# A change to a kernel

A Trainium2 kernel in raw Bass. Each change is traced through the code before it is run; then its result is given, and at the end why.

## The inputs

From the reference program:

~~~python
D_MODEL = 1024
BATCH = 1
SEQ = 512
DEPTH = 1
CHUNK = 64
EPS = 1e-6
D_CONV = D_MODEL
CONV_K = 31
SSM_EXPAND = 2
D_INNER = SSM_EXPAND * D_MODEL
SSM_HEADDIM = 64
SSM_HEADS = D_INNER // SSM_HEADDIM
SSM_GROUPS = 4
SSM_HPG = SSM_HEADS // SSM_GROUPS
SSM_STATE = 128
SSM_CONV_K = 4
N_BRANCHES = 2
IN_GLU = 2 * D_CONV
IN_Z = D_INNER
IN_XBC = D_INNER + 2 * SSM_GROUPS * SSM_STATE
IN_DT = SSM_HEADS
IN_GATE = N_BRANCHES * D_MODEL
D_IN_PROJ = IN_GLU + IN_Z + IN_XBC + IN_DT + IN_GATE
MOE_GROUPS = 8
MOE_EXPERTS_PER_GROUP = 8
N_EXPERTS = MOE_GROUPS * MOE_EXPERTS_PER_GROUP
MOE_TOP_K = 2
D_FF_EXPERT = D_MODEL // 2
MOE_BLOCK = 128
DEPTH_2 = 2
HEAD_DIM = 64
SB_HEADS = 8
SB_WIDTH = SB_HEADS * HEAD_DIM
NSA_HEADS = 8
NSA_KV_HEADS = 2
NSA_GROUP = NSA_HEADS // NSA_KV_HEADS
NSA_WIDTH = NSA_HEADS * HEAD_DIM
NSA_KV_WIDTH = NSA_KV_HEADS * HEAD_DIM
NSA_BRANCHES = 3
CMP_LEN = 32
CMP_STRIDE = 16
CMP_HIDDEN = 256
SEL_BLOCK = 64
SEL_TOP_N = 8
WINDOW = 512
def setup_inputs(seed=0):
    out = dict(first_inputs(seed))
    for name, value in second_inputs(seed + 1).items():
        if name != "x":
            out[name + "_2"] = value
    return out
def setup_inputs(seed=0):
    import zlib
    import numpy as np
    out = dict(_drawn_inputs(seed))
    spreads = {}
    factors = {'b_ada': 2.82,
     'norm1_g': 8.0,
     'cv_dw_b': 8.0,
     'cv_ln_g': 8.0,
     'cv_ln_b': 8.0,
     'ssm_conv_b': 8.0,
     'd_skip': 16.03,
     'ssm_norm_g': 8.0,
     'norm2_g': 6.066,
     'b_grp': 8.0,
     'b_er': 8.0,
     'norm_g_2': 5.763,
     'q_norm_g_2': 8.0,
     'k_norm_g_2': 8.0,
     'cmp_pe_2': 3.986,
     'cmp_b1_2': 8.0}
    for name, (base, spread) in spreads.items():
        noise = np.random.default_rng([zlib.crc32(name.encode()), seed]).standard_normal(out[name].shape)
        drawn = base * np.exp(spread * noise) if base else spread * noise
        out[name] = jnp.asarray(drawn.astype(out[name].dtype))
    for name, factor in factors.items():
        out[name] = (out[name] * factor).astype(out[name].dtype)
    return out
~~~

## The kernel

This version passes the check below. Parts that the changes do not touch are left out, as marked.

~~~python
import itertools
import math
from contextlib import ExitStack
import concourse.bass as bass
from concourse import mybir
F32 = mybir.dt.float32
I32 = mybir.dt.int32
U32 = mybir.dt.uint32
ALU = mybir.AluOpType
ACT = mybir.ActivationFunctionType
AX_X = mybir.AxisListType.X
P = 128
T = 512
NT = T // P
D = 1024
KD = D // P
EPS = 1e-6
CONV_K, SSM_K = 31, 4
D_INNER, HEADS, HD, GROUPS, STATE = 2048, 32, 64, 4, 128
KI = D_INNER // P
HPG = HEADS // GROUPS
XBC = D_INNER + 2 * GROUPS * STATE
KX = XBC // P
W_GLU, W_Z = 0, 2 * D
W_XBC = W_Z + D_INNER
W_DT = W_XBC + XBC
W_GATE = W_DT + HEADS
NEXP, NGRP, EPG, FF, TOPK = 64, 8, 8, 512, 2
NASG = T * TOPK
WIN = 32
LAYERS, SBH, NH, KVH = 2, 8, 8, 2
CMP_LEN, CMP_STRIDE, CMP_HID = 32, 16, 256
NCMP = (T - CMP_LEN) // CMP_STRIDE + 1
SCALE = HD ** -0.5
OFF = {0: 512, 2: 896, 1: 1024}
OFFW = {i: P * (NT - 1 - i) for i in OFF}
# ... lines 37 to 43 stand in the diff
LAST_BANKS = (0, 7, 1, 3, 4, 5, 6, 2)
C_BADA, C_N1, C_DWB, C_LNG, C_LNB, C_N2, C_FIN, C_NG2, C_C = 0, 48, 56, 64, 72, 80, 88, 96, 112
C_SCB, C_SNG, C_CB1, C_SCW, C_DWW = 120, 144, 160, 168, 264
AFTER = {}
for _kinds in (
    (("xbc_product", 24), ("glu_product", 16), ("z_product", 16), ("cvout_product", 2)),
    (("vec_turned", 6), ("x_turned", 8), ("xs_turned", 16), ("n2_turned", 8), ("out_turned", 8)),
    (("cols_ready", 2), ("silu_c_ready", 2), ("a_exp", 1), ("dt_soft", 3), ("cums_copied", 2), ("gexp", 4), ("eexp", 1), ("sines", 3)),
    (("mod_ready", 1), ("dt_sum", 1), ("ad_ready", 1), ("mod_rest", 1), ("wrg_ready", 1), ("rcol_ready", 1), ("gmax_ready", 1), ("ediff_ready", 1), ("cnt_ready", 1), ("windows_ready", 1), ("tab_ready", 1), ("angles_ready", 1)),
    (("n1_scaled", 8), ("yn_ready", 16), ("v_scaled", 8), ("x2_ready", 8)),
):
    _n = 0
    for _kind, _count in _kinds:
        AFTER[_kind] = _n
        _n += _count
X_FIRST, X_SECOND = 3, 6
def x_turned(k):
    return k + 1 if k < X_FIRST else AFTER["x_turned"] + k + 1
R_BIAS, R_LOGITS, R_TOKENS, R_COUNT, R_POS, R_TABLE = range(1, 7)
class Chain:
    def __init__(self, eng, sem):
        self.eng, self.sem, self.n, self.base = eng, sem, 0, 0
    def link(self, ins):
        ins.then_inc(self.sem, 1)
        self.n += 1
        self.eng.wait_ge(self.sem, self.base + self.n)
def build(nc, a, out):
    ctx = ExitStack()
    with ctx:
        sems = {}
        def S(name):
            if name not in sems:
                sems[name] = ctx.enter_context(nc.semaphore(name))
            return sems[name]
        def sb(name, cols, dt=F32):
            return ctx.enter_context(nc.sbuf_tensor(name, [P, cols], dt))
        PS = ctx.enter_context(nc.psum_tensor("PS", [P, 8, 512], F32))
        PSF = PS[:, :, :].rearrange("p b n -> p (b n)")
        NSLOT = 3
        ring = sb("ring", NSLOT * SLAB)
        xT_ = sb("xT", KD * T)
        nT_ = sb("nT", KD * T)
        S0 = sb("S0", 8192)
        S1 = sb("S1", 8448)
        TAIL = sb("TAIL", 10752)
        SQ_ = sb("SQ", 2 * T)
        RSTD = sb("RSTD", T)
        COL = sb("COL", 512)
        PECOL = sb("PECOL", 64)
        HG = sb("HG", 8)
        MOD = sb("MOD", 64)
        EPSC = sb("EPSC", 2)
        ident, ones = sb("ident", P), sb("ones", P)
        tri = sb("tri", 512)
        below = sb("below", P)
        above = sb("above", P)
        ntri = sb("ntri", P)
        nones = sb("nones", P)
        bd64 = sb("bd64", P)
        fold = sb("fold", WIN)
        DT_, AD_, LS = sb("DT", P), sb("AD", P), sb("LS", 2 * P)
        DTB, ALG = sb("DTB", HEADS), sb("ALG", HEADS)
        DSK = sb("DSK", KI)
        WDT_ = sb("WDT", KD * HEADS)
        def v3(ap, n):
            return ap.rearrange("p (a b) -> p a b", b=n)
        xT, nT, SQ = v3(xT_[:, :], T), v3(nT_[:, :], T), v3(SQ_[:, :], T)
        S2, S3 = TAIL[:, 0:4096], TAIL[:, 4096:8192]
        RR = TAIL[:, 9472:10752]
        X0 = v3(S0[:, 0:4096], D)
        VEC = v3(TAIL[:, 4096:4096 + 768], P)
        SCP = v3(S1[:, 8192:8448], 32)
        ROW = v3(TAIL[:, 5120:5120 + 1024], T)
        XP = v3(TAIL[:, 4096:4096 + 3 * 516], 516)
        CA = v3(TAIL[:, 6144:6144 + 1024], T)
        DTG = TAIL[:, 7168:7680]
        ADAP = TAIL[:, 7168:7680]
        XS = v3(S0[:, :], T)
        XD = v3(S1[:, 0:8192], D_INNER)
        BC = v3(S2, T)
# ... lines 124 to 203 left out
        for s_ in range(ADA0):
            ADA_AT[s_] = len(slabs)
            slabs.append((cols(w_ada, 0, ADA0 * 512, r0=2 * P * s_, rows=2 * P), "ada_rows", s_ + 1))
# ... lines 207 to 246 left out
        N2R = v3(TAIL[:, 0:4096], D)
        s1w = [4352]
        def small(n, dt=F32):
            ap = S1[:, s1w[0]:s1w[0] + n]
            s1w[0] += n
            return ap if dt == F32 else ap.bitcast(dt)
        WR = v3(small(KD * 72), 72)
        WRG, LGT = v3(small(KD * 72), 72), small(T)
        BRC, RCOL = small(72), small(NT)
        LG = v3(small(288), 72)
        EV, EI = v3(small(32), 8), v3(small(32, U32), 8)
        NM, GSUM, GEX, ESEL = small(4), small(4), v3(small(32), 8), v3(small(32), 8)
        GM, GFIRST, GEQ, GSC = small(4), small(4), v3(small(32), 8), v3(small(32), 8)
        EIF, OHG = v3(small(8), 2), v3(small(32), 8)
        SELP = small(256).rearrange("p (t e g) -> p t e g", t=NT, e=EPG)
        XE, DEN = small(4), small(4)
        EG = small(8)
        A0, CNT = small(512).rearrange("p (k t e) -> p k t e", k=2, e=NEXP), v3(small(256), NEXP)
        PP = small(512).rearrange("p (k t e) -> p k t e", k=2, e=NEXP)
        IOI, IOF, IOM, REV = small(64, I32), small(64), small(64), small(8)
        THR, TOTC, NWC, CMPT = small(16), small(1), small(1), small(16)
        TAB = sb("TAB", 3 * NEXP, I32)
        IOTW, PCW = S1[:, 4096:4128], S1[:, 4128:4129]
        PW, PWT = S1[:, 4160:4192], S1[:, 4192:4224]
        SLOTS, WTS = PW[:, 0:8], PW[:, 8:16].rearrange("p (k t) -> p k t", k=2)
        ROWS = TAIL[:, 4096:6144].rearrange("p (q t) -> p q t", q=4)
        XW = v3(TAIL[:, 6144:6400], WIN)
        HS, HR, HT = TAIL[:, 6400:6528], TAIL[:, 6528:6656], TAIL[:, 6656:6784]
        EQ, OH = TAIL[:, 6784:7040], v3(TAIL[:, 7040:7168], WIN)
        YO, WT, WT0 = TAIL[:, 7168:7424], TAIL[:, 7424:7936], SQ_[:, 0:512]
        E0 = None
        NSLAB1 = 38
        RING_AT = (1, 2, 0)
        def expert_pair(b):
            return (ring[:, 0:2 * SLAB] if b == 0 else S0[:, :]).rearrange("p (s k n) -> p s k n", s=2, n=FF)
        def expert_slot(b, j):
            if b == 0:
                return slot(NSLAB1 + RING_AT[j])
            return S1[:, 0:SLAB] if j == 2 else S0[:, SLAB * j:SLAB * (j + 1)]
        def expert_landed(eng, b, j, m):
            if b == 0:
                i = NSLAB1 + RING_AT[j]
                eng.wait_ge(S(f"slab{i % NSLOT}_landed"), 16 * (i // NSLOT + 1) + 16 * m)
            else:
                eng.wait_ge(S(f"row{j}_landed"), ROWS_LANDED + 16 * m + 16)
        def table(eng, row, e, lo, hi):
            return eng.value_load(TAB[0:1, bass.ds(NEXP * row + e, 1)], min_val=lo, max_val=hi)
        ROW_NWIN, ROW_BEFORE, ROW_END = range(3)
        MAXW = NEXP + NASG // WIN
        TABLES_DVE, TABLES_ACT = 8, 10
        def window_count(eng):
            return table(eng, ROW_END, NEXP - 1, NEXP, MAXW)
        def sp_moe(sp):
            def load(b, j, e):
                w = [a["w1"], a["w3"], a["w2"]][j][0]
                src = w[bass.ds(e, 1)].rearrange("o (p k) n -> (o p) (k n)", p=P)
                dst = expert_slot(b, j)
                sem = S(f"slab{(NSLAB1 + RING_AT[j]) % NSLOT}_landed") if b == 0 else S(f"row{j}_landed")
                sp.dma_start(dst, src).then_inc(sem, 16)
            for n, j in enumerate((2, 0, 1)):
                _, sem, value = slabs[NSLAB1 - NSLOT + n]
                sp.wait_ge(S(sem), value)
                if n == 0:
                    sp.dma_start(WR[:, :, 0:NGRP], cols(a["w_grp"][0], 0, NGRP)).then_inc(S("router_landed"), 16)
                    sp.dma_start(WR[:, :, NGRP:72], cols(a["w_er"][0], 0, NEXP)).then_inc(S("router_landed"), 16)
                load(0, j, 0)
                if n == 0:
                    sp.wait_ge(S("mix2_ready"), KD)
                    load(1, 0, 1)
                    load(1, 2, 1)
            load(1, 1, 1)
            sp.wait_ge(S("slots_turned"), 1)
            by_block = slots_d.rearrange("c (b i) -> b c i", i=WIN)
            for b in range(NT):
                sp.dma_start(by_block[b], PWT[WIN * b:WIN * b + 16, :]).then_inc(S("slots_moved"), 16)
            sp.wait_ge(S("slots_moved"), 16 * NT)
            sp.dma_start(TAIL[:, 4096:6144], slots_d.rearrange("c t -> (c t)").rearrange("(o n) -> o n", o=1).to_broadcast([P, 2048])) \
                .then_inc(S("slots_moved"), 16)
            sp.wait_ge(S("vector_milestone"), AFTER["tab_ready"] + 1)
            with sp.Fori(1, NEXP // 2) as m:
# ... lines 327 to 334 stand in the diff
            sp_second(sp)
        def pool_moe(pool):
            pool.wait_ge(S("mix2_ready"), KD)
            pool.wait_ge(S("fp"), 7 * (SSMP + 7))
            pool.wait_ge(S("vector_milestone"), AFTER["mod_rest"] + 1)
            pool.dma_start(shift_d.rearrange("(c p) -> p c", p=P), MOD[:, 24:32], allow_slow_non_contiguous=True) \
                .then_inc(S("shift_moved"), 16)
            pool.wait_ge(S("shift_moved"), 16)
            pool.dma_start(SHIFT, shift_d.rearrange("(p c) -> p c", c=KD)).then_inc(S("shift_moved"), 16)
            pool_masks(pool)
            pool.iota(IOI, [[1, NEXP]], base=0, channel_multiplier=0).then_inc(S("iota_ready"), 1)
            for k in range(KD - 2):
                pool.wait_ge(S("h_ready"), k + 1)
                pool.tensor_scalar(nT[:, k, :], xT[:, k, :], MOD[:, 32 + k:33 + k], None, ALU.mult).then_inc(S("n2_ready"), 1)
            pool.wait_ge(S("h_ready"), KD)
            pool.memset(YO, 0.0).then_inc(S("yo_act"), 1)
            pool.memset(WT, 0.0).then_inc(S("wt_ready"), 1)
            pool.wait_ge(S("rstd_used"), 3)
            pool.dma_start(POSI, a["positions_2"].to_broadcast([P, T])).then_inc(S("pos_landed"), 16)
            for j in range(4):
                pool.dma_start(PCOL[32 * j:32 * j + 32, :], a["inv_freq"].rearrange("(f o) -> f o", o=1)) \
                    .then_inc(S("pos_landed"), 16)
            pool_second(pool)
        def pe_moe(pe, mm, stats):
            pe.wait_ge(S("logits_copied"), 1)
            for t in range(NT):
                m = pe.transpose(PS[:, 3, 72 * t:72 * t + 72], LGT[0:72, P * t:P * t + P], ident[0:72, 0:72])
            m.then_inc(S("router_product"), 1)
            for n in range(8):
                t, half = n // 2, n % 2
                if n >= 3:
                    pe.wait_ge(S("n2_rows"), n - 2)
                else:
                    pe.wait_ge(S("h_ready"), KD)
                    pe.wait_ge(S("n2_ready"), KD)
                for k in range(4):
                    m = pe.transpose(PS[:, n % 3, P * k:P * k + P], nT[:, 4 * half + k, P * t:P * t + P], ident[:, :])
                m.then_inc(S("transposed"), 1)
            def place(o, l, r, start, stop=False):
                return pe.matmul(o, l, r, start=start, stop=stop, skip_group_check=True)
            pe.wait_ge(S("vector_milestone"), AFTER["cnt_ready"] + 1)
            for t in range(NT):
                m = mm(PS[0:NEXP, 4, 0:1], CNT[:, t, :], ones[:, 0:1], t == 0, t == NT - 1)
            m.then_inc(S("router_product"), 1)
            place(PS[:, 5, 0:4 * NEXP], above[:, :], CNT, True)
            for s_ in range(NT - 1):
                n = NT - 1 - s_
                place(v3(PS[:, 5, NEXP * (s_ + 1):4 * NEXP], NEXP), ones[:, :], CNT[:, s_, None, :].to_broadcast([P, n, NEXP]), False)
            pe.wait_ge(S("vector_milestone"), AFTER["windows_ready"] + 1)
            nw = NWC[0:NEXP, 0:1].to_broadcast([NEXP, P])
            place(v3(PS[:, 5, 0:4 * NEXP], NEXP), nw, above[0:NEXP, None, 0:NEXP].to_broadcast([NEXP, NT, NEXP]), False, True) \
                .then_inc(S("router_product"), 1)
            for n, r_ in enumerate((ident, above)):
                m = mm(PS[:, 3, NEXP * n:NEXP * n + NEXP], nw, r_[0:NEXP, 0:NEXP], True, True)
            m.then_inc(S("router_product"), 1)
            def gather():
                for t in range(NT):
                    for j in range(4):
                        m = mm(PS[WIN * j:WIN * j + WIN, 5, 0:256], OH[:, t, :], N2R[:, t, 256 * j:256 * j + 256], t == 0, t == NT - 1)
                m.then_inc(S("g_mm"), 1)
            def combine(i, bank):
                k = TURN_ORDER[i]
                r = slice(WIN * (k // 2), WIN * (k // 2) + WIN)
                return mm(PS[:, bank, :], YO[r, P * (k % 2):P * (k % 2) + P], WT[r, :], True, True)
            pe.wait_ge(S("n2_rows"), 8)
            pe.wait_ge(S("oh_ready"), 1)
            gather()
            pe.wait_ge(S("vector_milestone"), AFTER["tab_ready"] + 1)
            with pe.Fori(0, NEXP // 2) as m_:
                for b in range(2):
                    e = 2 * m_ + b
                    nwin = table(pe, ROW_NWIN, e, 1, T // WIN)
                    before = table(pe, ROW_BEFORE, e, 0, MAXW)
                    w13 = expert_pair(b)
                    w2 = v3(expert_slot(b, 2), D)
                    with pe.Fori(0, nwin) as i:
# ... lines 411 to 421 stand in the diff
                        pe.wait_ge(S("evac_b"), CREDIT + w)
                        pe.wait_ge(S("n2_rows"), 8)
                        for n in range(4):
                            m = combine(n, COMBINE_BANKS[n])
                        m.then_inc(S("comb_a"), 1)
                        expert_landed(pe, b, 2, m_)
                        pe.wait_ge(S("hts_ready"), w + 1)
                        for j in range(4):
                            for t in range(4):
                                m = mm(PS[WIN * t:WIN * t + WIN, 2, 0:256], HT[:, WIN * j:WIN * j + WIN], w2[:, j, 256 * t:256 * t + 256],
                                       j == 0, j == 3)
                        m.then_inc(S("y_part"), 1)
                        pe.wait_ge(S("oh_ready"), w + 2)
                        gather()
                        pe.wait_ge(S("evac_a"), CREDIT + w + 1)
                        pe.wait_ge(S("n2_rows"), 8)
                        for n in range(4, KD):
                            m = combine(n, COMBINE_BANKS[n])
                        m.then_inc(S("comb_b"), 1)
            total = window_count(pe)
            pe.wait_ge(S("wt_ready"), total + 1)
            pe.wait_ge(S("xw_ready"), total + 1)
            pe.wait_ge(S("evac_b"), CREDIT + total)
            pe.wait_ge(S("yo_act"), total + 1)
            pe.wait_ge(S("n2_rows"), 8)
            for n in range(KD):
                combine(n, LAST_BANKS[n]).then_inc(S("comb_last"), 1)
            pe_second(pe, mm, stats)
        def act_moe(act, squares_done, root):
            act.wait_ge(S("vector_milestone"), AFTER["rcol_ready"] + 1)
            for n in range(8):
                act.wait_ge(S("transposed"), AFTER["n2_turned"] + n + 1)
                act.activation(N2R[:, n // 2, 512 * (n % 2):512 * (n % 2) + 512], PS[:, n % 3, :], ACT.Copy,
                               scale=RCOL[:, n // 2:n // 2 + 1]) \
                    .then_inc(S("n2_rows"), 1)
            act.wait_ge(S("vector_milestone"), AFTER["gmax_ready"] + 1)
            for t in range(NT):
                act.activation(GEX[:, t, :], LG[:, t, 0:NGRP], ACT.Exp, bias=NM[:, t:t + 1],
                               accum_out=GSUM[:, t:t + 1]).then_inc(S("scalar_milestone"), 1)
            act.wait_ge(S("vector_milestone"), AFTER["ediff_ready"] + 1)
# ... lines 462 to 468 stand in the diff
                act.activation(YO, PS[:, 2, 0:256], ACT.Copy).then_inc(S("yo_act"), 1)
            act.wait_ge(S("vector_milestone"), AFTER["tab_ready"] + 1)
            total = window_count(act)
            with act.Fori(0, TABLES_ACT) as w:
                window_step(w)
            act.wait_ge(S("vector_milestone"), AFTER["angles_ready"] + 1)
            act.activation(S1[:, 7168:7168 + NA], RTM[:, 0:NA], ACT.Sin).then_inc(S("scalar_milestone"), 1)
            act.activation(S1[:, 7712:7712 + NA], PANG[:, 0:NA], ACT.Sin).then_inc(S("scalar_milestone"), 1)
            act.activation(BOTH_SQ, FIN_SQ, ACT.Sqrt, bias=EPSC[:, 0:1]).then_inc(S("scalar_milestone"), 1)
            with act.Fori(TABLES_ACT, total) as w:
                window_step(w)
            act.wait_ge(S("scalar_milestone"), AFTER["sines"] + 3)
            act.activation(SPARE[:, 3:4], EPSC[:, 0:1], ACT.Sqrt)
            for i, k in enumerate(TURN_ORDER):
                act.wait_ge(S("h2_ready"), i + 1)
                norm_square(act, SQ_BOTH, i, xT[:, k, :], BOTH_SQ[:, k:k + 1])
                if i % 2:
                    act.activation(nT[:, k, :], xT[:, k, :], ACT.Copy, scale=BOTH[:, k:k + 1]).then_inc(S("n_act"), 1)
            squares_done(KD)
            root(7, D, 1, bias=EPSC[:, 1:2])
            act_second(act)
        def dve_router_weights(dve, link, n):
            if n == 0:
                dve.wait_ge(S("router_landed"), 32)
                dve.tensor_tensor(WRG, WR, MOD[:, 32:40, None].to_broadcast([P, KD, 72]), ALU.mult) \
                    .then_inc(S("vector_milestone"), 1)
            if n == 3:
                dve.wait_ge(S("router_product"), R_BIAS)
                link(dve.tensor_tensor(BRC, PS[:, 6, 0:72], BR[:, :], ALU.add))
                dve.wait_ge(S("iota_ready"), 1)
                link(dve.tensor_copy(IOF, IOI))
                link(dve.tensor_scalar(THR, IOF[:, 0:16], float(WIN), None, ALU.mult))
                link(dve.memset(THR[:, 0:1], -1.0))
        def dve_moe(dve, link, rstd, scaled, norm_done, norms_done):
            norms_done()
            link(dve.tensor_scalar(IOM, IOF, float(NEXP), None, ALU.subtract))
            link(dve.tensor_scalar(REV, IOF[:, 0:NGRP], -1.0, float(NGRP), ALU.mult, ALU.add))
            link(dve.tensor_copy(IOTW, IOF[:, 0:WIN]))
            link(dve.tensor_tensor(EQ[:, 0:WIN], fold[:, :], IOTW, ALU.mult))
            link(dve.tensor_reduce(PCW, EQ[:, 0:WIN], AX_X, ALU.add))
            link(dve.memset(PW, 0.0))
            dve.wait_ge(S("rstd_root"), 3)
            dve.reciprocal(RCOL, RCOL).then_inc(S("vector_milestone"), 1)
            dve.wait_ge(S("vector_milestone"), AFTER["rcol_ready"] + 1)
            dve.wait_ge(S("router_product"), R_TOKENS)
            link(dve.tensor_tensor(LG, v3(PS[:, 3, 0:288], 72), RCOL[:, :, None].to_broadcast([P, NT, 72]), ALU.mult))
            link(dve.tensor_tensor(LG, LG, BRC[:, None, :].to_broadcast([P, NT, 72]), ALU.add))
            dve.memset(SPARE[:, 0:1], 0.0).then_inc(S("rstd_used"), 1)
            groups = LG[:, :, 0:NGRP]
            link(dve.tensor_reduce(GM, groups, AX_X, ALU.max))
            link(dve.tensor_tensor(GEQ, groups, GM[:, :, None].to_broadcast([P, NT, NGRP]), ALU.is_equal))
            link(dve.tensor_tensor(GSC, GEQ, REV[:, None, :].to_broadcast([P, NT, NGRP]), ALU.mult))
            link(dve.tensor_reduce(GFIRST, GSC, AX_X, ALU.max))
            dve.tensor_scalar(NM, GM, -1.0, None, ALU.mult).then_inc(S("vector_milestone"), 1)
            link(dve.tensor_tensor(OHG, REV[:, None, :].to_broadcast([P, NT, NGRP]),
                                   GFIRST[:, :, None].to_broadcast([P, NT, NGRP]), ALU.is_equal))
            link(dve.tensor_tensor(SELP, LG[:, :, NGRP:72].rearrange("p t (g e) -> p t e g", e=EPG),
                                   OHG[:, :, None, :].to_broadcast([P, NT, EPG, NGRP]), ALU.mult))
            link(dve.tensor_reduce(ESEL, SELP, AX_X, ALU.add))
            for t in range(NT):
                link(dve.max(EV[:, t, :], ESEL[:, t, :]))
                link(dve.max_index(EI[:, t, :], EV[:, t, :], ESEL[:, t, :]))
            dve.tensor_tensor(XE, EV[:, :, 1], EV[:, :, 0], ALU.subtract).then_inc(S("vector_milestone"), 1)
            link(dve.tensor_copy(EIF, EI[:, :, 0:2]))
            link(dve.scalar_tensor_tensor(out=EG.rearrange("p (k t) -> p t k", k=TOPK), in0=GFIRST[:, :, None].to_broadcast([P, NT, TOPK]),
                                          scalar=-float(EPG), in1=EIF, op0=ALU.mult, op1=ALU.add))
            link(dve.tensor_tensor(A0.rearrange("p k t e -> p (k t) e"), IOM[:, None, :].to_broadcast([P, 8, NEXP]),
                                   EG[:, :, None].to_broadcast([P, 8, NEXP]), ALU.is_equal))
            dve.tensor_tensor(CNT, A0[:, 0], A0[:, 1], ALU.add).then_inc(S("vector_milestone"), 1)
            dve.wait_ge(S("router_product"), R_COUNT)
            link(dve.tensor_copy(TOTC[0:NEXP, :], PS[0:NEXP, 4, 0:1]))
            link(dve.tensor_scalar(CMPT[0:NEXP, :], THR[0:NEXP, :], TOTC[0:NEXP, 0:1], float(WIN), ALU.is_lt, ALU.mult))
            dve.tensor_reduce(NWC[0:NEXP, :], CMPT[0:NEXP, :], AX_X, ALU.add).then_inc(S("vector_milestone"), 1)
            dve.wait_ge(S("router_product"), R_POS)
            link(dve.tensor_tensor(PP, A0, v3(PS[:, 5, 0:4 * NEXP], NEXP)[:, None, :, :].to_broadcast([P, TOPK, NT, NEXP]), ALU.mult))
            link(dve.tensor_reduce(SLOTS, PP.rearrange("p k t e -> p (k t) e"), AX_X, ALU.add))
            link(dve.tensor_tensor(v3(EQ, WIN), IOTW[:, None, :].to_broadcast([P, 8, WIN]),
                                   SLOTS[:, :, None].to_broadcast([P, 8, WIN]), ALU.is_equal))
            dve.tensor_scalar(IOTW, IOTW, float(WIN), None, ALU.add)
            dve.tensor_tensor(OH, v3(EQ[:, 0:128], WIN), v3(EQ[:, 128:256], WIN), ALU.add).then_inc(S("oh_ready"), 1)
            dve.wait_ge(S("router_product"), R_TABLE)
            link(dve.tensor_scalar(TAB[:, 0:2 * NEXP], PS[:, 3, 0:2 * NEXP], 1.0 / WIN, None, ALU.mult))
            dve.tensor_tensor(TAB[:, 2 * NEXP:], TAB[:, 0:NEXP], TAB[:, NEXP:2 * NEXP], ALU.add) \
                .then_inc(S("vector_milestone"), 1)
            dve.wait_ge(S("scalar_milestone"), AFTER["gexp"] + NT)
            dve.wait_ge(S("scalar_milestone"), AFTER["eexp"] + 1)
            link(dve.scalar_tensor_tensor(out=DEN, in0=XE, scalar=1.0, in1=GSUM, op0=ALU.add, op1=ALU.mult))
            link(dve.reciprocal(WTS[:, 0, :], DEN))
            link(dve.tensor_tensor(WTS[:, 1, :], WTS[:, 0, :], XE, ALU.mult))
            dve.transpose(out=PWT, in_=PW).then_inc(S("slots_turned"), 1)
            def rows_in(n, step):
                dve.wait_ge(S("g_mm"), n)
                dve.transpose(out=XW, in_=PS[:, 5, 0:256].rearrange("p (i k) -> p k i", k=KD)).then_inc(S("window_step"), 1)
                dve.wait_ge(S("window_step"), step)
                dve.tensor_tensor(XW, XW, SHIFT[:, :, None].to_broadcast([P, KD, WIN]), ALU.add).then_inc(S("xw_ready"), 1)
            def add_chunk(i, bank):
                k = TURN_ORDER[i]
                return dve.scalar_tensor_tensor(out=xT[:, k, :], in0=PS[:, bank, :], scalar=MOD[:, 40 + k:41 + k],
# ... lines 567 to 574 stand in the diff
                dve.wait_ge(S("comb_a"), w + 1)
                for n in range(4):
                    m = add_chunk(n, COMBINE_BANKS[n])
                m.then_inc(S("evac_a"), 1)
                rows_in(w + 2, 4 * w + 4)
                dve.wait_ge(S("comb_b"), w + 1)
                for n in range(4, KD):
                    m = add_chunk(n, COMBINE_BANKS[n])
                m.then_inc(S("evac_b"), 1)
                dve.wait_ge(S("wt_ready"), w + 1)
                for k in range(TOPK):
                    m = dve.scalar_tensor_tensor(out=(WT0, WT)[k], in0=ROWS[:, k, :], scalar=PCW, in1=ROWS[:, TOPK + k, :],
                                                 op0=ALU.is_equal, op1=ALU.mult)
                m.then_inc(S("window_step"), 1)
                dve.wait_ge(S("window_step"), 4 * w + 5)
                dve.tensor_scalar(PCW, PCW, float(WIN), None, ALU.add)
                dve.tensor_tensor(WT, WT, WT0, ALU.add).then_inc(S("wt_ready"), 1)
                next_choice(w + 2, 4 * w + 6)
            def next_choice(n, step):
                dve.wait_ge(S("oh_ready"), n)
                dve.tensor_tensor(v3(EQ, WIN), IOTW[:, None, :].to_broadcast([P, 8, WIN]),
                                  SLOTS[:, :, None].to_broadcast([P, 8, WIN]), ALU.is_equal).then_inc(S("window_step"), 1)
                dve.wait_ge(S("window_step"), step)
                dve.tensor_scalar(IOTW, IOTW, float(WIN), None, ALU.add)
                dve.tensor_tensor(OH, v3(EQ[:, 0:128], WIN), v3(EQ[:, 128:256], WIN), ALU.add).then_inc(S("oh_ready"), 1)
            dve.wait_ge(S("shift_moved"), 32)
            rows_in(1, 1)
            next_choice(1, 2)
            dve.wait_ge(S("slots_moved"), 16 * NT + 16)
            total = window_count(dve)
            with dve.Fori(0, TABLES_DVE) as w:
                window_step(w)
            dve_tables(dve)
            with dve.Fori(TABLES_DVE, total) as w:
                window_step(w)
            dve.wait_ge(S("evac_b"), CREDIT + total)
            for i, k in enumerate(TURN_ORDER):
                dve.wait_ge(S("comb_last"), i + 1)
                add_chunk(i, LAST_BANKS[i]).then_inc(S("h2_ready"), 1)
            for i in range(1, KD):
                norm_add(dve, SQ_BOTH, i)
            rstd()
            dve_second(dve, link, rstd, scaled, norm_done)
        SLAB2 = NSLAB1 + 3 * (NEXP // 2)
        SQB, RTB = 24, 4
        SQL, RTL, PJL, MGL, MPL, EARLY = 15, 8, 31, 32, 28, 4
        W_KC, W_KW, W_NZ = 4 * 512 + 512, 4 * 512 + 512 + 512, 3352
        SBQ, SBK = v3(S0[:, 0:2048], T), v3(S0[:, 2048:4096], T)
        SBV, YA = v3(S0[:, 4096:6144], 512), v3(S0[:, 6144:8192], T)
        NQ, YB = v3(S1[:, 0:2048], T), v3(S1[:, 2048:4096], T)
        KSD, KWD = v3(S1[:, 4096:5120], T), v3(S1[:, 5120:6144], T)
        VS, VW = v3(S1[:, 6144:6656], P), v3(S1[:, 6656:7168], P)
        NA = T + NCMP
        COS, COSC = S1[:, 7168:7168 + T], S1[:, 7168 + T:7168 + NA]
        SIN, SINC = S1[:, 7712:7712 + T], S1[:, 7712 + T:7712 + NA]
        RP = S1[:, 8256:8384]
        GT = v3(DT_[:, 0:96], 24)
        W2C = LS[:, :].rearrange("p (y h d) -> p y h d", y=2, h=2)
        LP = AD_
        FIN_SQ, BOTH_SQ, BOTH = LP[:, 48:56], LP[:, 56:64], LP[:, 64:72]
        FIN_RSTD = TAIL[:, 4608:5120]
        SQ_N2, SQ_BOTH = KD, 2 * KD
        def square_sum(base):
            return TAIL[:, 4096:4608] if base > SQB else TAIL[:, 8448:8960]
        def norm_square(act, base, i, src, scale=1.0):
            act.wait_ge(S("square_used"), base + max(0, i - 2))
            act.activation(SQ[:, i % 2, :] if i else square_sum(base), src, ACT.Square, scale=scale).then_inc(S("square_ready"), 1)
        def norm_add(dve, base, i):
            dve.wait_ge(S("square_ready"), base + i + 1)
            dve.wait_ge(S("square_used"), base + i - 1)
            dve.tensor_tensor(square_sum(base), square_sum(base), SQ[:, i % 2, :], ALU.add).then_inc(S("square_used"), 1)
        def norm_sum(pe, base, bank):
            pe.wait_ge(S("square_used"), base + KD - 1)
            pe.matmul(PS[:, bank, :], ones[:, :], square_sum(base), start=True, stop=True).then_inc(S("square_used"), 1)
        def entry_order(L):
            return TURN_ORDER if L == 0 else tuple(range(KD))
        def entry_gain(L, k):
            return BOTH[:, k:k + 1] if L == 0 else COL[:, C_NG2 + KD * L + k:C_NG2 + KD * L + k + 1]
        def entry_base(L):
            return SQ_BOTH if L == 0 else SQB + SQL * L
# ... lines 655 to 734 left out
        def sp_second(sp):
# ... lines 736 to 755 left out
            for L in range(LAYERS):
                steps = plan(L)
                for j, (src, n, _, _) in enumerate(steps):
                    if j >= NSLOT:
                        _, _, sem, value = steps[j - NSLOT]
                        sp.wait_ge(S(sem), (7 * (MIXP + SSMP) if sem == "fp" else 0) + per[sem] * L + value)
                    else:
                        if L:
                            sp.wait_ge(S("fp"), 7 * (MIXP + SSMP + NPAIR * (L - 1) + PRJ + 14 + 2 * j))
                        if L == 0 and j == 0:
                            last_ring = table(sp, ROW_END, NEXP - 2, 1, MAXW)
                            sp.wait_ge(S("y_part"), CREDIT + last_ring)
                    i = SLAB2 + j
                    sp.dma_start(v3(slot2(j)[:, 0:src.shape[1] * n], n), src).then_inc(S(f"slab{i % NSLOT}_landed"), 16)
            for t in range(NT):
                sp.wait_ge(S("out_rows"), 2 * t + 2)
                sp.dma_start(out[0].rearrange("(t p) d -> p t d", p=P)[:, t, :], OUTB[:, t, :]).then_inc(S("stored"), 16)
            sp.wait_ge(S("stored"), 16 * NT)
# ... lines 774 to 784 left out
        def pool_second(pool):
            for L in range(LAYERS):
# ... lines 787 to 821 left out
                def proj_sums(q):
                    sl, blocks, s_, previous, _, _, _ = proj_pair(q)
# ... lines 824 to 828 left out
                    pair_matrix_sums(pool, MIXP + SSMP + NPAIR * L + q, blocks, s_)
# ... lines 830 to 857 left out
        def pe_second(pe, mm, stats):
            def acc(o, l, r, start, stop=False):
                return pe.matmul(o, l, r, start=start, stop=stop, skip_group_check=True)
            for L in range(LAYERS):
# ... lines 862 to 941 left out
                def proj_products(q):
                    sl, blocks, s_, _, (xb_, yb_), _, _ = proj_pair(q)
# ... lines 944 to 947 left out
                    seven_products(pe, MIXP + SSMP + NPAIR * L + q, xb_, yb_, 5, blocks, s_, 4, nT, tuple(TP[:, r] for r in range(4)),
# ... lines 949 to 1109 left out
                def fast_pair(p, B, sums_, sum_waits, started=None, start_next=None):
                    sl, _, kc, _, _ = pair(p)
                    blocks, s_ = pair_blocks(p)
# ... lines 1113 to 1125 left out
                    merged = CREDIT + 2 * KD * L + KD
                    seven_products(pe, n, b, b + 1, zb, blocks, s_, kc, B, sums_, sum_waits,
                                   (S("merged"), merged + 4 if p == 14 else 0), (S("merged"), merged + KD if p == 14 else 0),
# ... lines 1129 to 1151 left out
        def act_second(act):
            for L in range(LAYERS):
# ... lines 1154 to 1330 left out
                def up_copy(p, br):
                    for e in range(2):
                        n = 2 * (p - 6 * br) + e
                        act.wait_ge(S("combined"), 2 * (MIXP + SSMP + NPAIR * L + PRJ + p) + e + 1)
                        if br:
                            act.wait_ge(S("merged"), CREDIT + 2 * KD * L + n + 1)
                        act.activation(YU[:, n, :], PS[:, 2 * (p % 2) + e, :], ACT.Copy).then_inc(S("mg_evac"), 1)
                def sigmoid(src, br, n):
                    act.wait_ge(S("merged"), CREDIT + 2 * KD * L + KD * br + (n - 1 if n >= 2 else 0))
# ... lines 1340 to 1400 left out
        def dve_second(dve, link, rstd, scaled, norm_done):
            dve.wait_ge(S("scalar_milestone"), AFTER["sines"] + 3)
            dve.wait_ge(S("mask_ready"), 2)
            for L in range(LAYERS):
# ... lines 1405 to 1628 left out
                def merge(br, n):
                    dve.wait_ge(S("mg_evac"), MGL * L + 16 * br + 9 + n)
                    if br == 0:
                        dve.tensor_tensor(MG[:, n, :], YU[:, n, :], SG[:, n % 2, :], ALU.mult).then_inc(S("merged"), 1)
                    else:
                        ln(dve.tensor_tensor(YU[:, n, :], YU[:, n, :], SG[:, n % 2, :], ALU.mult))
                        dve.tensor_tensor(MG[:, n, :], MG[:, n, :], YU[:, n, :], ALU.add).then_inc(S("merged"), 1)
# ... lines 1636 to 1647 left out
                for p in range(10, 14):
# ... lines 1649 to 1651 left out
                    if p >= 11:
                        dve.wait_ge(S("merged"), CREDIT + 2 * KD * L + KD + 2 * (p - 10) + 2)
# ... lines 1654 to 1676 left out
        def seven_products(pe, n, b, yb_, zb, blocks, s_, kc, B, sums_, sum_waits, first_half, second_half, between=None,
# ... lines 1678 to 1686 left out
            if started != "done":
# ... lines 1688 to 1692 left out
                product(Y2, s_[0], sums_[0], True, 0 if started else 1)
# ... lines 1694 to 1702 left out
            product(X2, s_[3], B[:, kc:2 * kc, THALF:T], False)
# ... lines 1704 to 1707 left out
            product(Y1, s_[2], sums_[2], False)
# ... lines 1709 to 1711 left out
            product(Z, s_[1], sums_[1], True)
# ... lines 1713 to 1715 left out
        def pair_matrix_sums(pool, n, blocks, s_):
            (a11, a12), (a21, a22) = blocks
            pool.tensor_tensor(s_[0], a21, a22, ALU.add).then_inc(S("matrix_sum"), 1)
            pool.wait_ge(S("matrix_sum"), 4 * n + 1)
            pool.tensor_tensor(s_[1], s_[0], a11, ALU.subtract).then_inc(S("matrix_sum"), 1)
            pool.wait_ge(S("matrix_sum"), 4 * n + 2)
            pool.tensor_tensor(s_[3], a12, s_[1], ALU.subtract).then_inc(S("matrix_sum"), 1)
            pool.tensor_tensor(s_[2], a11, a21, ALU.subtract).then_inc(S("matrix_sum"), 1)
# ... lines 1724 to 1744 left out
        def _(sp):
            def decay_rows(heads):
                for h in heads:
                    if h >= NEB:
                        sp.wait_ge(S("y_mm"), 2 * ((h - NEB) // 2 + 1))
                    elif h >= NEB - 3:
                        sp.wait_ge(S("xbc_done"), KX)
                    elif h >= 2:
                        _, sem, value = slabs[GL0 + 2 - NSLOT]
                        sp.wait_ge(S(sem), value)
                    else:
                        sp.wait_ge(S("rr_stored"), 16)
                    sp.dma_start(head_tile(h), rr_d[h:h + 1, :].to_broadcast([P, PACK])) \
                        .then_inc(S(f"row{head_buffer(h)}_landed"), 16)
            for t, r0, src in vec_rows[0::2]:
                sp.dma_start(VEC[r0:r0 + src.shape[0], t, :], src).then_inc(S("vec_landed"), 16)
            sp.dma_start(X0, a["x"][0].rearrange("(t p) d -> p t d", p=P)).then_inc(S("x_landed"), 16)
            for i, (src, _, _) in enumerate(slabs):
                if i == XBC_AT[KX // 4 - 1]:
                    decay_rows(range(2))
                if i == GL0 + 2:
                    decay_rows(range(2, HEADS))
                    sp.wait_ge(S("y_mm"), HEADS)
                if i >= NSLOT:
                    _, sem, value = slabs[i - NSLOT]
                    sp.wait_ge(S(sem), value)
                sp.dma_start(v3(slot(i), src.shape[2]), src).then_inc(S(f"slab{i % NSLOT}_landed"), 16)
            sp_moe(sp)
        @block.gpsimd
        def _(pool):
            for name in CREDITED:
                pool.sem_inc(S(name), CREDIT)
# ... lines 1777 to 1793 left out
            for j in range(P // WIN):
                pool.wait_ge(S("const_ready"), 7 + j)
                select(fold[:, :], [[-1, WIN]], -WIN * j, 1, ALU.not_equal, 1.0)
# ... lines 1797 to 1864 left out
            def mix_matrix_sums(p):
                i, blocks, s_, _, _, _, _ = mix_pair(p)
# ... lines 1867 to 1876 left out
                pair_matrix_sums(pool, SSMP + p, blocks, s_)
# ... lines 1878 to 1907 left out
        def _(pe):
            def mm(o, l, r, start, stop):
                return pe.matmul(o, l, r, start=start, stop=stop)
# ... lines 1911 to 1948 left out
            def first_rows(s_):
                landed(pe, ADA_AT[s_])
                w = v3(slot(ADA_AT[s_]), ADA0 * 512)
                for k in (2 * s_, 2 * s_ + 1):
# ... lines 1953 to 1959 left out
            for s_ in range(1, ADA0):
                first_rows(s_)
# ... lines 1962 to 1987 left out
            for c in range(KX):
# ... lines 1989 to 1992 left out
                if c == 4:
# ... lines 1994 to 1998 left out
                    for i in (0, 1, 2):
                        for m_ in range(i + 1, NT):
                            o0 = OFF[i] + P * (m_ - i - 1)
                            m = mm(PSF[0:HEADS, 1024 + o0:1024 + OFF[i] + OFFW[i]], AD[:, m_, :],
                                   tri[:, 0:P * (NT - m_)], m_ == i + 1, m_ == NT - 1)
# ... lines 2004 to 2121 left out
            def ssm_products(q):
# ... lines 2123 to 2131 left out
                blocks, s_ = ssm_pair(q)
                seven_products(pe, q, b, yb_, zb, blocks, s_, KD, XS, SSM_T, tuple((S("xs_sum"), v) for v in (8, 12, 4, 16)),
# ... lines 2134 to 2149 left out
            def mix_products(p, B, sums_, sum_waits, first_half=(None, 0), second_half=(None, 0)):
                i, blocks, s_, b, zb, _, _ = mix_pair(p)
# ... lines 2152 to 2158 left out
                seven_products(pe, SSMP + p, b, b + 1, zb, blocks, s_, 4, B, sums_, sum_waits, first_half, second_half)
# ... lines 2160 to 2385 left out
        def _(dve):
# ... lines 2387 to 2404 left out
            def gain(s_, g_):
                link(dve.scalar_tensor_tensor(out=MOD[:, s_:s_ + 8], in0=MOD[:, s_:s_ + 8], scalar=1.0,
# ... lines 2407 to 2665 left out
~~~

## The check

Each version is built for the chip and then run in the instruction-level simulator with its race detector on. The run must end, and the outputs must be finite and agree with the reference within bounds. A version can fail by a data race, a semaphore race, a deadlock, NaN or inf, wrong values, a read of memory that it has not written, or a refusal by the build. The simulator fills memory that was never written with NaN and refuses most reads of bytes that still belong to an earlier tile.

## Change 1, to the kernel above

~~~diff
--- before.py
+++ after.py
@@ -37,7 +37,7 @@
 PACK = 1280
 SLAB = 4096
 CREDIT = 1
-CREDITED = ("h_mm", "y_part", "evac_a", "evac_b", "merged")
+CREDITED = ("h1_mm", "h_mm", "y_part", "evac_a", "evac_b", "merged")
 LAYER_STEPS = 206
 TURN_ORDER = (0, 2, 4, 6, 1, 3, 5, 7)
 COMBINE_BANKS = (1, 3, 4, 6, 7, 1, 3, 4)
@@ -327,8 +327,9 @@
                 for b in range(2):
                     e = 2 * m + b
                     end = table(sp, ROW_END, e - 2, 1, MAXW)
+                    sp.wait_ge(S("h1_mm"), CREDIT + end)
+                    load(b, 0, e)
                     sp.wait_ge(S("h_mm"), CREDIT + end)
-                    load(b, 0, e)
                     load(b, 1, e)
                     sp.wait_ge(S("y_part"), CREDIT + end)
                     load(b, 2, e)
@@ -411,11 +412,15 @@
                         w = before + i
                         pe.wait_ge(S("xw_ready"), w + 1)
                         expert_landed(pe, b, 0, m_)
-                        expert_landed(pe, b, 1, m_)
-                        for k in range(KD):
-                            for j in range(4):
-                                m = mm(v3(PS[WIN * j:WIN * j + WIN, 0, 0:2 * P], P), XW[:, k, :],
-                                       w13[:, :, k, P * j:P * j + P], k == 0, k == KD - 1)
+                        for s_ in range(2):
+                            if s_:
+                                expert_landed(pe, b, 1, m_)
+                            for k in range(KD):
+                                for j in range(4):
+                                    m = mm(PS[WIN * j:WIN * j + WIN, 5 * s_, 0:P], XW[:, k, :],
+                                           w13[:, s_, k, P * j:P * j + P], k == 0, k == KD - 1)
+                            if s_ == 0:
+                                m.then_inc(S("h1_mm"), 1)
                         m.then_inc(S("h_mm"), 1)
                         pe.wait_ge(S("wt_ready"), w + 1)
                         pe.wait_ge(S("yo_act"), w + 1)
@@ -462,7 +467,7 @@
             act.activation(XE, XE, ACT.Exp).then_inc(S("scalar_milestone"), 1)
             act.activation(SPARE[:, 3:4], EPSC[:, 0:1], ACT.Silu)
             def window_step(w):
-                act.wait_ge(S("h_mm"), CREDIT + w + 1)
+                act.wait_ge(S("h1_mm"), CREDIT + w + 1)
                 act.activation(HS, PS[:, 0, 0:P], ACT.Silu).then_inc(S("hs_ready"), 1)
                 act.wait_ge(S("comb_b"), w + 1)
                 act.wait_ge(S("y_part"), CREDIT + w + 1)
@@ -567,8 +572,9 @@
                                                 in1=xT[:, k, :], op0=ALU.mult, op1=ALU.add)
             def window_step(w):
                 dve.wait_ge(S("hs_ready"), w + 1)
+                dve.wait_ge(S("h_mm"), CREDIT + w + 1)
                 dve.tensor_tensor(HR.rearrange("p (k c) -> p k c", k=4), HS.rearrange("p (c k) -> p k c", k=4),
-                                  PS[:, 0, P:2 * P].rearrange("p (c k) -> p k c", k=4), ALU.mult).then_inc(S("window_step"), 1)
+                                  PS[:, 5, 0:P].rearrange("p (c k) -> p k c", k=4), ALU.mult).then_inc(S("window_step"), 1)
                 dve.wait_ge(S("window_step"), 4 * w + 3)
                 dve.transpose(out=HT, in_=HR).then_inc(S("hts_ready"), 1)
                 dve.wait_ge(S("evac_b"), CREDIT + w)
~~~

### Trace

1. The diff, hunk by hunk.
 - Hunk 1: `CREDITED` gains `"h1_mm"`, so the pool adds `CREDIT` = 1 to a new semaphore at the start.
 - Hunk 2 (`sp_moe`): `load(b, 0, e)` now waits `h1_mm >= CREDIT + end`. `load(b, 1, e)` keeps the `h_mm` wait.
 - Hunk 3 (`pe_moe`): one product of width 256 in bank 0 becomes two of width 128. With `s_`=0 the output is bank 0, columns 0:128, ending in `h1_mm`. With `s_`=1 it is bank 5, columns 0:128, ending in `h_mm`. The wait for w3 moves between them.
 - Hunk 4 (`act_moe`): Silu waits `h1_mm` instead of `h_mm`.
 - Hunk 5 (`dve_moe`): adds a wait on `h_mm`, and the second operand moves to `PS[:, 5, 0:P]`.

2. The credit. `for name in CREDITED: pool.sem_inc(S(name), CREDIT)` raises `h1_mm` to 1, and PE adds one per window. ACT waits 1 + w + 1: 2 at w=0, 7 at w=5, `total`+1 at the last. Could the credit stand in for a PE increment? Window w's target is the credit plus w+1 PE increments, so it needs all of them. Only one PE instruction per window carries `h1_mm`, because `if s_ == 0` sits after the k loop. No other printed line uses the name. MAXW is 64 + 32 = 96, so values stay small. The whole count of semaphores against the 256 on the core, of which some are reserved, cannot be formed from the printed lines; growth is one.

3. Shapes in the PE hunk. Before, the output was [32, 2, 128] and the moving operand `w13[:, :, k, P*j:P*j+P]` was [128, 2, 128]. Now each output is [32, 128] and `w13[:, s_, k, P*j:P*j+P]` is [128, 128]; the stationary `XW[:, k, :]` stays [128, 32]. `5 * s_` gives banks 0 and 5. Each output is 512 bytes, inside one bank. Start partitions 0, 32, 64 and 96 are the same four column tiles as before.

4. Accumulation. In each half, each quadrant j gets `start` at k=0 and `stop` at k=7. The Trainium skill's PSUM page says a first matmul clears the bits of the whole bank on the quadrants it writes. Is some group open in bank 5 at that time? The earlier `gather()` runs t=0..3 with start and stop, and is complete in PE order before the loop or before the next window. The four-quadrant interleave by j touches separate quadrants. No partial sum is cut, in bank 0 or in bank 5.

5. Bank 5 is where `gather()` puts rows for the next window. Can the new product overwrite rows not yet read?
 - Window 0: the first `gather()` makes `g_mm` 1. `rows_in(1, 1)` waits it, transposes `PS[:, 5, 0:256]` into XW with a `window_step` increment, waits that, then adds SHIFT and raises `xw_ready`.
 - PE opens window w with `pe.wait_ge(S("xw_ready"), w + 1)`. At w=0 that is 1, supplied by pool or DVE code as in the old protocol; the printed increment is DVE's add in `rows_in`, and it follows the completed transpose.
 - Window w: its gather makes `g_mm` w+2, and `rows_in(w + 2, 4*w + 4)` raises `xw_ready` to w+2, which window w+1 awaits.
 The words "by pool" above are wrong: no printed pool line raises `xw_ready`; only `rows_in` does. So bank 5 is drained before either half starts.

6. The reverse direction: can the gather in window w overwrite the up product before DVE reads it? DVE reads `PS[:, 5, 0:P]` into HR with a `window_step` increment, waits `4 * w + 3`, then transposes HR to HT with `hts_ready`. PE waits `hts_ready >= w + 1` before the y product, and `gather()` stands after it. Counting `window_step`: `rows_in(1)` 1, `next_choice` 2, HR 3 at w=0; then 4, 5, 6, and HR of w=1 is 7 = 4·1+3. The counts are untouched, and the HR read ends before the gather begins.

7. PSUM conflicts while DVE reads bank 5. After `h_mm`, PE runs `combine(n, COMBINE_BANKS[n])` for n=0..3: banks 1, 3, 4, 6. It cannot pass `hts_ready` until DVE is done. While ACT reads bank 0 for Silu, PE writes bank 5, then 1, 3, 4, 6. ACT's bank 0 read is followed by `hs_ready`, the DVE product, `hts_ready` and PE's wait, so window w+1's bank 0 write comes later. The y product's bank 2 is guarded by `yo_act` as before.

8. Does DVE know that both operands exist? HS comes by `hs_ready >= w+1`. ACT no longer waits `h_mm`, so `hs_ready` no longer implies the second half; `dve.wait_ge(S("h_mm"), CREDIT + w + 1)` supplies that, on the last matmul of `s_`=1. The operands are one SBUF and one PSUM tensor, [128, 4, 32] each, legal for VectorE.

9. Buffers that relied on ACT's old wait. HS at w was read by DVE for w-1 before `hts_ready` w, which PE awaited before window w's products, so `h1_mm` carries the order. YO is written after the `comb_b` and `y_part` waits, unchanged. HT at w is rewritten after `h_mm` of w, behind PE's y product of w-1. XW is rewritten after `g_mm` w+2, behind both halves of window w.

10. Earlier load of w1. For b=0, j=0 is slot (38+1)%3 = 0 and j=1 is slot 1; `expert_pair(0)` is ring 0:8192 with s=0 the first 4096 columns. For b=1, j=0 and j=1 are S0 0:4096 and 4096:8192. So `s_`=0 reads only the j=0 slot. SP waits `h1_mm >= 1 + end`, where `end` is the window count through expert e-2. At m=1, b=0 that is all windows of expert 0; at m=31, b=1 all through expert 61. The skill's tensor page says matmuls complete in program order, so the increment on the last one covers all 32, in every window of that expert.

11. Landing semaphores. Could `load(b, 0, e)` raise `slab0_landed` while an older wait on it is pending? Every `expert_landed(pe, b, 0, m_)` for e-2 precedes that expert's `h1_mm`. The wait for j=1 now precedes only `h_mm`, and `load(b, 1, e)` still waits `h_mm`. One DMA per semaphore is in flight.

12. Cycles. PE's `s_`=1 waits for w3 of e, whose load needs `h_mm` of e-2, already past. SP's next wait, `y_part`, is likewise for e-2. At the edge, the final `combine(n, LAST_BANKS[n])` writes bank 5 after `xw_ready >= total + 1`, so `rows_in(total + 1)` has read it. No engine is left waiting on a later event.

13. Weighing. The riskiest new access is the product into bank 5, shared with the gather. It is closed by `xw_ready` before and `hts_ready` after. The early w1 load is closed by `h1_mm` on the last `s_`=0 matmul. Values are the same sums in the same k order. Left-out lines could hold another user of `h1_mm` or bank 5 in that span, but none shows. The forecast is a pass.

Verdict before the run: it passes the check (chance of passing: 92 in 100).

### Result

The version passed the check. It also gave the right result on a Trainium2 chip.

## Why change 1 passed

A near version failed with a data race:

~~~text
PsumBankConflict: PSUM bank conflict (core 0): Activation READ(PS) and the earlier PE WRITE(PS) both use PSUM bank 0, partitions 0-31, and nothing orders them: the earlier instruction is PE instruction #1694 and engine Activation is only synchronized with PE instructions through #1685.
Prior Instruction I-3771 :  PE Matmult out=[dt.float32@PS_set+128:[[4096, 32], [1, 128]]] in=[dt.float32@ring_set+5120:[[12288, 128], [1, 128]], dt.float32@TAIL_set+6208:[[10752, 128], [1, 32]]] start_tensor_calc=False stop_tensor_calc=False tile_size=(128, 32) tile_position=(0, 0) 
[cut]
~~~

From that version to this one:

~~~diff
--- before.py
+++ after.py
@@ -418,5 +418,5 @@
                             for k in range(KD):
                                 for j in range(4):
-                                    m = mm(PS[WIN * j:WIN * j + WIN, 0, P * s_:P * s_ + P], XW[:, k, :],
+                                    m = mm(PS[WIN * j:WIN * j + WIN, 5 * s_, 0:P], XW[:, k, :],
                                            w13[:, s_, k, P * j:P * j + P], k == 0, k == KD - 1)
                             if s_ == 0:
@@ -575,5 +575,5 @@
                 dve.wait_ge(S("h_mm"), CREDIT + w + 1)
                 dve.tensor_tensor(HR.rearrange("p (k c) -> p k c", k=4), HS.rearrange("p (c k) -> p k c", k=4),
-                                  PS[:, 0, P:2 * P].rearrange("p (c k) -> p k c", k=4), ALU.mult).then_inc(S("window_step"), 1)
+                                  PS[:, 5, 0:P].rearrange("p (c k) -> p k c", k=4), ALU.mult).then_inc(S("window_step"), 1)
                 dve.wait_ge(S("window_step"), 4 * w + 3)
                 dve.transpose(out=HT, in_=HR).then_inc(S("hts_ready"), 1)
~~~

The change lets ACT start on half an answer. Its Silu now waits only `act.wait_ge(S("h1_mm"), CREDIT + w + 1)`, while PE goes straight on to the w3 product. What keeps this legal is the output `PS[WIN * j:WIN * j + WIN, 5 * s_, 0:P]`: the first half is in bank 0, the second in bank 5, so the two engines use different banks.

The near version wrote the second half to `0, P * s_:P * s_ + P`, other columns of bank 0. Its message names that pair: an Activation read and a PE write at `PS_set+128`, partitions 0-31. The operands `ring_set+5120` and `TAIL_set+6208` make it the k=2, j=0 matmul of the w3 half, ninth in that half. Activation was synchronized through #1685, nine before #1694, which fits `h1_mm` ending the first half. Disjoint columns do not help: the Trainium skill's PSUM page counts collisions by bank × quadrant. Before the change, the `h_mm` wait covered both halves.

Bank 5 is shared with `gather()`. `xw_ready >= w + 1` follows DVE's read of the gathered rows, and `hts_ready >= w + 1` holds the next gather until DVE has read the w3 product. DVE's added `h_mm` wait replaces what `hs_ready` no longer implies.

The trace in hindsight. The forecast was right. Step 7 decided it: during the Silu read of bank 0, PE writes bank 5 and then banks 1, 3, 4, 6, and stops at `hts_ready`. That is the very overlap on which the near version failed. Steps 5 and 6 close the sharing of bank 5 with the gather.

Step 5 is false in "supplied by pool or DVE code": the printed increment of `xw_ready` is only DVE's, in `rows_in`. The same step corrects this. The other counts hold on recount, among them 2, 7 and `total`+1 in step 2 and `window_step` 3 and 7 in step 6.

Step 2 left the semaphore total open and step 13 left unprinted users of `h1_mm` or bank 5 open; the pass settles both for this build.

To carry over. When a wait is moved up so that one engine reads the first part of a PSUM result while PE produces the rest, check that the rest goes to another bank or another quadrant, not just other columns, and that the earlier user of the new place is ordered both before and after.
